# A change to a kernel

A Trainium2 kernel in raw Bass. Each change is traced through the code before it is run; then its result is given, and at the end why.

## The inputs

From the reference program:

~~~python
D_MODEL = 2048
BATCH = 1
SEQ = 256
DEPTH = 1
DEC_BATCH = 8
DEC_SEQ = 8
PAST_LEN = 2048
PAGE_SIZE = 128
SSM_WIDTH = 1024
SSM_GROUP_SIZE = 16
SSM_GROUPS = SSM_WIDTH // SSM_GROUP_SIZE
SSM_STATE = 64
DT_MIN = 0.001
DT_MAX = 0.1
HEAD_DIM = 128
HEADS_PER_GROUP = 4
WINDOWS = (128, 512, 2048)
DILATIONS = (1, 4, 16)
N_DIL_GROUPS = len(WINDOWS)
N_ATTN_HEADS = N_DIL_GROUPS * HEADS_PER_GROUP
QKV_WIDTH = N_ATTN_HEADS * HEAD_DIM
ATTN_OUT_WIDTH = HEADS_PER_GROUP * HEAD_DIM
ATTN_Q_BLOCK = 128
IN_SPLITS = (SSM_WIDTH, SSM_WIDTH + QKV_WIDTH, SSM_WIDTH + 2 * QKV_WIDTH,
             SSM_WIDTH + 3 * QKV_WIDTH, SSM_WIDTH + 3 * QKV_WIDTH + D_MODEL)
IN_WIDTH = SSM_WIDTH + 3 * QKV_WIDTH + 2 * D_MODEL
PEER_HEADS = 8
PEER_N_KEYS = 128
PEER_EXPERTS = PEER_N_KEYS ** 2
PEER_TOPK = 16
PEER_HALF_DIM = 128
PEER_QUERY_DIM = 2 * PEER_HALF_DIM
PEER_TOKEN_BLOCK = 128
DEEPNORM_ALPHA = (2.0 * DEPTH) ** 0.25
DEEPNORM_BETA = (8.0 * DEPTH) ** -0.25
LN_EPS = 1e-5
~~~

The reference program's inputs, by name, type and shape:

~~~text
x_prompt: float32 [1, 256, 2048]
x_sample: float32 [8, 8, 2048]
cache_kv_w128: float32 [8, 128, 2, 4, 128]
cache_kv_w512: float32 [8, 512, 2, 4, 128]
cache_kv_w2048: float32 [8, 2048, 2, 4, 128]
state_ssm: float32 [8, 64, 64, 2]
w_in: float32 [2048, 9728]
ssm_log_dt: float32 [64]
ssm_a_re: float32 [64, 64]
ssm_a_im: float32 [64, 64]
ssm_b_re: float32 [64, 64, 16]
ssm_b_im: float32 [64, 64, 16]
ssm_c_re: float32 [64, 16, 64]
ssm_c_im: float32 [64, 16, 64]
ssm_d: float32 [1024]
ssm_w_glu: float32 [1024, 1024]
w_branch_ssm: float32 [1024, 2048]
w_branch_attn: float32 [512, 2048]
w_out: float32 [2048, 2048]
ln1_g: float32 [2048]
ln1_b: float32 [2048]
peer_w_q: float32 [2048, 2048]
peer_sub_keys_1: float32 [128, 128]
peer_sub_keys_2: float32 [128, 128]
peer_u: float32 [16384, 2048]
peer_v: float32 [16384, 2048]
ln2_g: float32 [2048]
ln2_b: float32 [2048]
~~~

## The kernel

This version passes the check below. Parts that the changes do not touch are left out, as marked.

~~~python
from contextlib import ExitStack, contextmanager
import numpy as np
import concourse.bass as bass
from concourse import mybir
F32 = mybir.dt.float32
I32 = mybir.dt.int32
U32 = mybir.dt.uint32
ALU = mybir.AluOpType
ACT = mybir.ActivationFunctionType
AX = mybir.AxisListType
P = 128
D = 2048
KT = D // P
SEQ = 256
NB, NS = 8, 8
SAMPLE = NB * NS
T = SEQ + SAMPLE
PT = SEQ // P
HALF = D // 2
WS = 1024
QUADS = WS // P
# ... lines 22 to 24 left out
HD = 128
NG, NJ = 3, 4
WINDOWS, DILS = (128, 512, 2048), (1, 4, 16)
NHEAD = NG * NJ
QKV_TILES = 3 * NHEAD
CLASSES = (1, 4, NS)
CBLK = sum(CLASSES)
PAIRS = NJ // 2
# ... lines 33 to 40 left out
PH, PK, PTOP = 8, 128, 16
EXPERTS = PH * PTOP
# ... lines 43 to 54 stand in the diff
ROUND = 1.5 * 2.0 ** 23
TWO_PI_HI = 6.28125
TWO_PI_LO = 2.0 * float(np.pi) - TWO_PI_HI
PI_SAFE = 3.1415925
RING = 4
WSLOT = KT * P
# ... lines 61 to 70 left out
N_X = QUADS + QKV_TILES
# ... lines 72 to 75 left out
A_Q = A_OUT + KT
A_ALL = A_Q + KT
# ... lines 78 to 84 stand in the diff
QPARTS = KT // 2
A_DOTS = [4, 4, 4, 3, 3] + [3, 2] * 5 + [3] + [1] * 12 + [0] * 4
A_ADDS = [0, 0, 0, 2, 2] + [2, 3] * 5 + [2] + [1] * 16
U_TO = [A_PRE + sum(A_DOTS[:i + 1]) for i in range(SLOTS_B)]
# ... lines 89 to 95 stand in the diff
HEAD_EVAC = [max(N_SSM, N_SSM - O_FILL + PER_HEAD * (j + 1)) for j in range(NJ)]
assert HEAD_EVAC[PAIRS - 1] == N_SSM and HEAD_EVAC[-1] == N_X
SLOTS = 12
assert FILLS == SLOTS
# ... lines 100 to 102 left out
        self.eng, self.sem, self.done, self.base, self.i, self.per = eng, sem, 0, 0, None, 0
    def link(self, ins):
        self.done += 1
        ins.then_inc(self.sem, 1)
        if self.i is None:
            self.eng.wait_ge(self.sem, self.done)
        else:
            self.eng.wait_ge(self.sem, self.i * self.per + self.done)
# ... lines 111 to 118 left out
class Region:
    def __init__(self, arena, lo, hi):
        self.arena, self.at, self.hi = arena, lo, hi
    def take(self, *shape):
        n = int(np.prod(shape))
        lo = self.at
        self.at += n + n % 2
        assert self.at <= self.hi, (self.at, self.hi, shape)
        v = self.arena[:, lo:lo + n]
        if len(shape) > 1:
            c = "abcd"[:len(shape)]
            v = v.rearrange(f"p ({' '.join(c)}) -> p {' '.join(c)}", **dict(zip(c[1:], shape[1:])))
        return v
def spread(ap, dim, n):
    shape = list(ap.shape)
    return ap.unsqueeze(dim).to_broadcast(shape[:dim] + [n] + shape[dim:])
def layer_kernel(nc, A, O):
    with ExitStack() as ctx:
        COLS = 53200
        arena = ctx.enter_context(nc.sbuf_tensor("arena", [P, COLS], F32))
        ps = ctx.enter_context(nc.psum_tensor("ps", [P, 8, 512], F32))
        def sem(name):
            return ctx.enter_context(nc.semaphore(name))
        r = Region(arena, 0, COLS)
        xT = r.take(KT, T)
        ring = r.take(RING, WSLOT)
        ident = r.take(P)
        lo_qkv = r.at
        qkv = r.take(QKV_TILES, T)
        lo_g = r.at
# ... lines 149 to 152 left out
        hi_rot = r.at
# ... lines 154 to 160 left out
        lo_m = r.at
# ... lines 162 to 209 left out
        ptn = r.take(NG, SAMPLE)
        osamp = r.take(P)
        assert r.at <= lo_fin
        def at(lo, *shape):
# ... lines 214 to 229 stand in the diff
        lo_h = lo_acc + D
# ... lines 231 to 237 stand in the diff
        hT_a = r.take(KT, SAMPLE)
        q_a = r.take(HALF)
        qT_a = r.take(2 * PAIRED, P)
        x_a = r.take(HALF)
# ... lines 242 to 245 left out
        m_a = r.take(HALF)
        mT_a = r.take(KT, SAMPLE)
        g1_a, b1_a = r.take(HALF), r.take(HALF)
        mT = at(lo_m, KT, SEQ)
# ... lines 250 to 265 stand in the diff
        v16 = r.take(2, PTOP)
        i16 = r.take(2, PTOP)
        if16 = r.take(2, PTOP)
        t16 = r.take(PTOP)
        p16 = r.take(PTOP)
# ... lines 271 to 292 stand in the diff
        x_in = [sem(f"x_in_{c}") for c in range(4)]
        small_in = sem("ssm_small_in")
# ... lines 295 to 297 left out
        idx_ready = sem("expert_indices")
        b_in, c_in = sem("b_in"), sem("c_in")
        bb_ready, bt_done, bt_ready = sem("b_scaled"), sem("b_transposed"), sem("b_staged")
        cc_ready = sem("c_staged")
        bu_ready, bu_free = sem("bu_ready"), sem("bu_free")
        rotx_ready, magx_ready = sem("rotx_ready"), sem("magx_ready")
        h_ready, y_done, fin_done = sem("h_ready"), sem("y_done"), sem("final_copied")
        ypre_ready, g_ready = sem("ypre_ready"), sem("gelu_ready")
# ... lines 306 to 316 left out
        o_done, o_ready = sem("attended"), sem("attention_out")
        os_ready = sem("sample_attention_staged")
        sg_ready, merged = sem("gates_sigmoid"), sem("merged")
        ln_in = sem("ln1_in")
        resid, mean_done, cent, sq_ready, var_done = (
            sem("residual"), sem("mean"), sem("centred"), sem("squared"), sem("variance"))
        rv_ready, rs_ready, nrm, h_done = sem("rv"), sem("rsqrt"), sem("normed"), sem("h_feature")
        qh_ready, psc_done, sx_ready = sem("query_staged"), sem("subkey_scores"), sem("scores_out")
# ... lines 325 to 328 left out
        stat_in, stat_done = sem("half_statistics"), sem("statistics_joined")
        a_sq, a_rt = sem("sample_variance"), sem("sample_rsqrt")
# ... lines 331 to 344 stand in the diff
            eng.sem_inc(passed, 1)
        def slot(k):
            return ring[:, k, :].rearrange("p (k m) -> p k m", m=P)
        block = ctx.enter_context(nc.Block())
        @block.sync
        def _(sp):
            def load(k, src, cols=WSLOT):
                sp.dma_start(ring[:, k, 0:cols], src).then_inc(wsem[k], 16)
# ... lines 353 to 402 left out
            def stream(lo, hi):
                assert (hi - lo) % RING == 0 and lo % RING == 0
                with sp.Fori(0, (hi - lo) // RING) as i:
                    for k in range(RING):
                        sp.wait_ge(used, i * RING + (lo - RING + k + 1))
                        load(k, A["w"][i * RING + (lo + k)])
            stream(N_GLU + RING, N_GLU + A_BS)
            sp.wait_ge(o_ready, 3 * PAIRS)
            for dst, name in ((x_a, "x_halves"), (g1_a, "g1_halves"), (b1_a, "b1_halves")):
                sp.dma_start(dst, A[name]).then_inc(a_in, 16)
            sp.wait_ge(stored, (NJ + 1) * 16)
# ... lines 414 to 420 stand in the diff
                for c in range(2):
                    sp.dma_start(htok_a[hh * SAMPLE:(hh + 1) * SAMPLE, c * HALF:(c + 1) * HALF],
                                 h_a[c * SAMPLE:(c + 1) * SAMPLE, :]).then_inc(packed, 16)
            stream(N_GLU + A_Q + RING, N_B)
            for n in range(N_B, N_MERGE):
                sp.wait_ge(used, n - RING + 1)
# ... lines 427 to 430 left out
            stream(N_MERGE, N_OUT + RING)
# ... lines 432 to 451 stand in the diff
                    ins = pe.matmul(out, lhs(k), rhs(k), start=(k == 0), stop=(k == n - 1))
                return ins
            for n in range(N_PRE):
                pe.wait_ge(wsem[n % RING], 16 * (n // RING + 1))
# ... lines 456 to 463 left out
            def tile(kind, x, parts=(0, 1)):
                m = SSM_AT[kind, x]
                n = N_PRE + m
                if 0 in parts:
                    pe.wait_ge(wsem[n % RING], 16 * (n // RING + 1))
                    pe.wait_ge(evac, n - 1)
                s = slot(n % RING)
                for t in range(min(parts) * KT // 2, (max(parts) + 1) * KT // 2):
                    ins = pe.matmul(ps[:, n % 2, 0:T], s[:, t, :], xT[:, t, :], start=(t == 0), stop=(t == KT - 1))
                if 1 in parts:
                    ins.then_inc(used, 1)
# ... lines 475 to 480 left out
            def b_u(q, j):
# ... lines 482 to 484 left out
                for part in range(2):
                    for i in (j, j + 1):
                        lo = 32 * i
# ... lines 488 to 491 left out
            def c_h(q, j):
# ... lines 493 to 495 left out
                for part in range(2):
                    for i in (j, j + 1):
                        lo = 32 * i
# ... lines 499 to 505 left out
            for q in range(QUADS):
                last = q + 1 == QUADS
                tile("head", 2 * q)
# ... lines 509 to 515 left out
                    tile("head", 2 * q + 1, (0,))
                    b_u(q + 1, 0)
                    tile("head", 2 * q + 1, (1,))
# ... lines 519 to 644 left out
            def halves(bank, lhs, chunk, first):
                for b in range(2):
                    for c in range(2):
                        ins = pe.matmul(ps[c * SAMPLE:(c + 1) * SAMPLE, bank + b, :], lhs,
                                        chunk[:, c * HALF + b * 512:c * HALF + (b + 1) * 512],
                                        start=first, stop=True, skip_group_check=True)
                return ins
# ... lines 652 to 752 left out
            def merge_tile(i, k):
                p = 4 * (k % 2)
                def at(t):
                    n = 3 * k + t
                    pe.wait_ge(wsem[n % RING], i * (3 * 16) + 16 * (N_B // RING + n // RING + 1))
                    return slot(n % RING)
# ... lines 759 to 771 left out
            def add_to_mean(t):
                pe.wait_ge(resid, t + RING + 1)
                return pe.matmul(ps[:, 4, 0:SEQ], onesm, xT[:, t, 0:SEQ], start=(t == 0), stop=(t == KT - 1),
                                 skip_group_check=True)
            pe.wait_ge(ln_in, 2 * 16)
            for t in range(KT):
# ... lines 778 to 780 left out
                matmuls(ps[:, k, 0:SEQ], lambda u: slot(k)[:, u, :], lambda u: mT[:, u, :], KT).then_inc(used, 1)
# ... lines 782 to 786 left out
            for t in range(KT):
                if t % 4 == 0:
# ... lines 789 to 804 stand in the diff
                pe.wait_ge(sx_ready, i * RING + (k + 1))
                for a in range(PT):
                    ins = pe.matmul(ps[:, 2 + p, a * PK:(a + 1) * PK], qh[:, p, a * P:(a + 1) * P],
                                    k12[:, p, :], start=(a == 0), stop=(a == PT - 1), skip_group_check=True)
                ins.then_inc(psc_done, 1)
            with pe.Fori(0, KT // RING) as i:
                for k in range(RING):
                    pe.wait_ge(wsem[k], i * 16 + (16 * (N_OUT // RING) + 16))
                    pe.wait_ge(qh_ready, i * RING + (k + 1))
                    matmuls(ps[:, k % 2, 0:SEQ], lambda t: slot(k)[:, t, :], lambda t: xT[:, t, 0:SEQ],
                            KT).then_inc(used, 1)
# ... lines 816 to 859 stand in the diff
                act.sem_inc(s, n)
            act.wait_ge(small_in, 7 * 16)
            act.activation(s_dt, s_dt, ACT.Exp).then_inc(su_dt, 1)
            act.wait_ge(su_arg, 1)
            act.activation(mag, s_u, ACT.Exp).then_inc(su_act, 1)
# ... lines 865 to 1021 left out
            for i in range(KT):
                act.wait_ge(used, N_B + 3 * i + 2)
                act.wait_ge(merged, i + 1)
                b0 = 4 * (i % 2)
# ... lines 1026 to 1035 left out
            for c in range(4):
                act.wait_ge(cent, c + 1)
                act.activation(sq[:, 4 * c:4 * c + 4, :], xT[:, 4 * c:4 * c + 4, 0:SEQ], ACT.Square).then_inc(sq_ready, 1)
            act.wait_ge(rv_ready, 1)
            act.activation(rs, rv, ACT.Sqrt).then_inc(rs_ready, 1)
            for t in range(KT):
# ... lines 1042 to 1052 stand in the diff
                    act.wait_ge(used, i * RING + (N_OUT + k + 1))
                    act.wait_ge(psc_done, i * RING + (k + 1))
                    act.activation(qh[:, p, :], ps[:, p, 0:SEQ], ACT.Copy).then_inc(qh_ready, 1)
                    act.wait_ge(psc_done, i * RING + (k + 3))
# ... lines 1057 to 1080 stand in the diff
            chain = Chain(pool, poc)
            pool.wait_ge(su_rot, 1)
            def rotation(i, j):
                pool.wait_ge(h_ready, i * PER_QUAD + (j + 1))
# ... lines 1085 to 1138 left out
            def sample_rows(table, e, buf, sem_):
                off = bass.IndirectOffsetOnAxis(eidx_a[:, e:e + 1].bitcast(I32), 0)
# ... lines 1141 to 1145 left out
                sample_rows("peer_u", e, ub[e % URING], usem[e % URING])
            def sample_v(e):
                if e == 0:
                    pool.wait_ge(a_sx, 2)
                if e >= VA:
                    pool.wait_ge(va_used, e - VA + 1)
                sample_rows("peer_v", e, vb[e % VA], vsem[e % VA])
# ... lines 1153 to 1155 left out
            for i in range(SLOTS_B):
                for e in range(U_FROM[i], U_TO[i]):
# ... lines 1158 to 1200 stand in the diff
            TT, TS, STT = dve.tensor_tensor, dve.tensor_scalar, dve.scalar_tensor_tensor
            dve.wait_ge(su_dt, 1)
# ... lines 1203 to 1355 left out
            def refined_root():
                link(TT(lnr[:, 3:4], lnr[:, 2:3], lnr[:, 1:2], ALU.mult))
                link(TT(lnr[:, 3:4], lnr[:, 3:4], lnr[:, 1:2], ALU.mult))
                link(TS(lnr[:, 3:4], lnr[:, 3:4], -0.5, 1.5, ALU.mult, ALU.add))
                link(TT(lnr[:, 1:2], lnr[:, 1:2], lnr[:, 3:4], ALU.mult))
# ... lines 1361 to 1367 left out
            def half_norm(n, f, g, b, bank, out):
                dve.wait_ge(stat_done, n)
                link(dve.tensor_copy(bna, ps[:, bank, 0:2]))
                link(TT(lnr[:, 2:3], bna[:, 0:1], bna[:, 0:1], ALU.mult))
                link(TT(lnr[:, 2:3], bna[:, 1:2], lnr[:, 2:3], ALU.subtract))
                link(TS(lnr[:, 2:3], lnr[:, 2:3], EPS, None, ALU.add))
                dve.reciprocal(lnr[:, 0:1], lnr[:, 2:3]).then_inc(a_sq, 1)
                STT(halved(out), f, bna[:, 0:1], halved(g), ALU.subtract, ALU.mult)
                dve.wait_ge(a_rt, n)
# ... lines 1377 to 1382 stand in the diff
                ins = TT(joined[:, c * SAMPLE:(c + 1) * SAMPLE], ident[:, 0:SAMPLE], ident[:, SAMPLE:P], ALU.add)
            link(ins)
            link(TS(joined, joined, 0.5, None, ALU.mult))
            dve.wait_ge(a_sig, 2)
            dve.wait_ge(used, N_GLU + A_OUT)
# ... lines 1388 to 1391 left out
            dve.wait_ge(used, N_GLU + A_Q)
# ... lines 1393 to 1399 stand in the diff
                    for s in range(2):
                        ins = dve.max(v16[:, s, lo:lo + 8], sc2[:, s, :])
# ... lines 1402 to 1422 left out
                TS(ab[:, 0, :].bitcast(U32), p16.bitcast(U32), 4, None, ALU.logical_shift_right)
                link(TS(ab[:, 1, :].bitcast(U32), p16.bitcast(U32), PTOP - 1, None, ALU.bitwise_and))
                link(dve.tensor_copy(abf, ab.bitcast(U32)))
# ... lines 1426 to 1451 stand in the diff
                    dve.wait_ge(packed, 4 * 16)
                dve.wait_ge(usem[k], 16 * (e // URING + 1))
                dve.tensor_tensor_reduce(ub[k], ub[k], htok_a, 1.0, 0.0, ALU.mult, ALU.add,
                                         act_a[:, e:e + 1]).then_inc(ua_used, 1)
            def sample_add(e):
                if e % PTOP == 0:
                    one = slice(e, e + PTOP)
                    dve.wait_ge(a_gelu, e // PTOP + 1)
                    link(TT(wgt_a[:, one], gel_a[:, one], gate_a[:, one], ALU.mult))
                k = e % VA
                dve.wait_ge(vsem[k], 16 * (e // VA + 1))
                if e:
                    dve.wait_ge(va_used, e)
                    STT(acc_a, vb[k], wgt_a[:, e:e + 1], acc_a, ALU.mult, ALU.add).then_inc(va_used, 1)
                else:
                    TS(acc_a, vb[k], wgt_a[:, 0:1], None, ALU.mult).then_inc(va_used, 1)
            def sample_steps(i):
                if i < PAIRED - 2:
                    sample_topk(i + 2)
# ... lines 1471 to 1477 stand in the diff
                    sample_add(e)
            dve.wait_ge(peer_in, 2 * 16)
# ... lines 1480 to 1500 left out
            dve.reciprocal(rv, var).then_inc(rv_ready, 1)
            dve.wait_ge(rs_ready, 1)
            link(TT(nt, var, rs, ALU.mult))
            link(TT(nt, nt, rs, ALU.mult))
            link(TS(nt, nt, -0.5, 1.5, ALU.mult, ALU.add))
            link(TT(rs, rs, nt, ALU.mult))
# ... lines 1507 to 1592 stand in the diff
    return np.ascontiguousarray(w.reshape(k, P, N // n, n).transpose(2, 1, 0, 3))
def constants():
    f = np.float32
# ... lines 1596 to 1599 left out
    for g, (w, d) in enumerate(zip(WINDOWS, DILS)):
        off = (P + np.arange(P))[:, None] - np.arange(SEQ)[None, :]
        ok = (off >= 0) & (off <= w) & (off % d == 0)
        dist[:, g] = np.where(ok, off, FAR)
        for b in range(NB):
            for i in range(NS):
                row = i % CLASSES[g] + d * np.arange(P)
                off = w + i - row
# ... lines 1608 to 1611 left out
    mask = np.ones((P, T))
    mask[:, SEQ::NS] = 0
# ... lines 1614 to 1620 stand in the diff
        "dist_n": np.tile(dist_n, (2, 1, 1)).astype(f),
    }
def lay_out(x):
# ... lines 1624 to 1627 left out
    u, heads, gs, ga = w[:QUADS], w[QUADS:QUADS + QKV_TILES], w[N_X:N_X + KT], w[N_X + KT:]
# ... lines 1629 to 1638 left out
    lo = WS + 3 * NHEAD * HD
# ... lines 1640 to 1650 left out
    def blocks(re, im):
        both = np.stack([re, im], axis=2).reshape(QUADS, PER_QUAD, 2, 64, 2, 16)
# ... lines 1653 to 1663 left out
    both = np.stack([np.concatenate(ks, axis=3), np.concatenate(vs, axis=3)])
    both = both.reshape(2, PAIRS, 2, 2, CSTEPS, P, CBLK, P).transpose(1, 0, 4, 5, 2, 3, 6, 7)
# ... lines 1666 to 1670 left out
    out["x_halves"] = half_rows(x["x_sample"].reshape(SAMPLE, D))
    for to, name in (("g1", "ln1_g"), ("b1", "ln1_b"), ("g2", "ln2_g"), ("b2", "ln2_b")):
        out[f"{to}_halves"] = half_rows(np.tile(x[name], (SAMPLE, 1)))
# ... lines 1674 to 1679 stand in the diff
    import concourse.bacc as bacc
    from concourse.bass_utils import run_bass_kernel_spmd
    arrays = lay_out({k: np.asarray(v) for k, v in inputs.items()})
    nc = bacc.Bacc("TRN2", target_bir_lowering=False, num_devices=1)
    A = {k: nc.dram_tensor(f"in_{k}", v.shape, F32, kind="ExternalInput").ap() for k, v in arrays.items()}
    O = {k: nc.dram_tensor(f"out_{k}", s, F32, kind="ExternalOutput").ap() for k, s in OUTS.items()}
# ... lines 1686 to 1693 left out
~~~

## The check

Each version is built for the chip and then run in the instruction-level simulator with its race detector on. The run must end, and the outputs must be finite and agree with the reference within bounds. A version can fail by a data race, a semaphore race, a deadlock, NaN or inf, wrong values, a read of memory that it has not written, or a refusal by the build. The simulator fills memory that was never written with NaN and refuses most reads of bytes that still belong to an earlier tile.

## Change 1, to the kernel above

~~~diff
--- before.py
+++ after.py
@@ -43,12 +43,15 @@
 HEADS = PT * PH
 PAIRED = PH // 2
 EA = PAIRED * PTOP
-LAG = 2
-AHEAD = 24
-ROWS = HEADS * PTOP
-DIAGS = 4
-URING, VRING = 4, 8
+URING = 4
 VA = 4
+SLABS = PK
+EARLY = 80
+GROUP = 4
+GROUPS = SEQ // GROUP
+GRING = 4
+SBANKS = 4
+VPAIRS = PK // 2
 ALPHA = 2.0 ** 0.25
 EPS = 1e-5
 NEG = -3.0e38
@@ -78,7 +81,10 @@
 N_B = N_GLU + A_ALL
 N_MERGE = N_B + 3 * KT
 N_OUT = N_MERGE + KT
-N_ALL = N_OUT + KT
+N_U = N_OUT + KT
+N_V = N_U + SLABS
+N_ALL = N_V + 2 * VPAIRS
+assert N_U % RING == 0 and N_V % RING == 0
 assert N_GLU % RING == 0 and A_ALL % RING == 0
 SLOTS_B = 2 * KT
 A_PRE = 6
@@ -89,7 +95,9 @@
 V_TO = [sum(A_ADDS[:i + 1]) for i in range(SLOTS_B)]
 U_FROM, V_FROM = [A_PRE] + U_TO[:-1], [0] + V_TO[:-1]
 assert U_TO[-1] == EA and V_TO[-1] <= EA
-LATE = 9
+S_FINAL, S_STAT = 6, 12
+GATES_T = (30, 54)
+Y_SAMPLE = 60
 HEAD_DOTTED = [next(i for i in range(SLOTS_B) if U_TO[i] >= (h + 1) * PTOP) for h in range(PAIRED)]
 assert all(V_TO[i] <= PTOP * sum(d < i for d in HEAD_DOTTED) for i in range(SLOTS_B))
 FILLS = N_X - N_SSM
@@ -214,16 +222,13 @@
             return Region(arena, lo, COLS).take(*shape)
         segs = [lo_qkv + (PER_HEAD * j + 1) * T for j in range(NJ)]
         ub = [at(lo, D) for lo in segs]
-        diag = at(segs[0] + D, DIAGS, P)
         qh = at(segs[1] + D, 2, SEQ)
         r = Region(arena, segs[2] + D, segs[2] + 8 * T)
         k12 = r.take(2, PK)
-        adiag = r.take(P)
         joined = r.take(P)
         r = Region(arena, segs[3] + D, segs[3] + 8 * T)
         pairs = r.take(SAMPLE)
         onesm = r.take(P)
-        iota = r.take(PTOP)
         ln1 = r.take(2, KT)
         lo_v = lo_a
         lo_acc = lo_v + (VA - 1) * D
@@ -231,7 +236,7 @@
         lo_m = lo_h + D
         lo_gg = lo_m + 2 * D
         assert lo_gg + D == hi_rot
-        vb = [at(lo_g, D)] + [at(lo_v + k * D, D) for k in range(VA - 1)] + [at(k * D, D) for k in range(VRING - VA)]
+        vb = [at(lo_g, D)] + [at(lo_v + k * D, D) for k in range(VA - 1)]
         acc_a, htok_a = at(lo_acc, D), at(lo_h, D)
         r = Region(arena, lo_v, lo_acc)
         y_a, h_a = r.take(HALF), r.take(HALF)
@@ -250,16 +255,12 @@
         sq = mT
         r = Region(arena, lo_m, lo_gg)
         g2_a, b2_a, yt_a = r.take(HALF), r.take(HALF), r.take(HALF)
-        yt = at(lo_m, D)
-        g2, b2 = at(lo_acc, D), at(lo_h, D)
         r = Region(arena, lo_gg, hi_rot)
         gsg = r.take(2, 2, SEQ)
         gp = r.take(2, 2, SEQ)
-        htok = [at(hi_rot, D), at(lo_gg, D)]
         lo_sx = hi_rot + QUADS * T
         sx = at(lo_sx, PT, 2 * PH, PK)
         sx_a = at(lo_sx, 2 * PAIRED, PK)
-        quarter = at(lo_sx, 512)
         r = Region(arena, lo_sx + HALF, lo_sx + D)
         var, rv, rs, nt = (r.take(SEQ) for _ in range(4))
         r = Region(arena, lo_sx + PT * 2 * PH * PK, COLS)
@@ -271,22 +272,31 @@
         ab = r.take(2, PTOP)
         abf = r.take(2, PTOP)
         e12 = r.take(2, PTOP)
-        gsum = r.take(PAIRED)
-        gsum_b, ginv = r.take(HEADS), r.take(1)
+        gsum = r.take(PH)
         oh = r.take(2, PTOP, PTOP)
         cand = r.take(PTOP, PTOP)
         sc2 = r.take(2, PK)
-        eidx = r.take(PT, EXPERTS)
-        gate = r.take(PT, EXPERTS)
-        idxs = r.take(2, 2, 8)
-        act_ = r.take(2 * PTOP)
-        gel = r.take(HEADS, PTOP)
-        wgt = r.take(PTOP)
+        picks = r.take(PT, 3, EXPERTS)
         eidx_a, gate_a, act_a, gel_a, wgt_a = (r.take(EA) for _ in range(5))
         bns = r.take(4, 6)
         bna = r.take(2)
         bnx = r.take(2)
         lnr = r.take(4)
+        numbers = r.take(PK)
+        iota = numbers[:, 0:PTOP]
+        adiag = r.take(P)
+        wt = at(lo_qkv, SLABS, SEQ)
+        assert lo_qkv + SLABS * SEQ <= lo_sx
+        r = Region(arena, lo_sx, lo_sx + PT * 2 * PH * PK)
+        picksT = r.take(3, SEQ)
+        hot1 = r.take(GRING, GROUP, EARLY)
+        hot2 = r.take(GRING, GROUP, PK)
+        r = Region(arena, lo_sx, lo_sx + PT * 2 * PH * PK)
+        bns_p = r.take(PT, 4, 6)
+        bna_p = r.take(PT, 2)
+        lnr_p = r.take(4, PT)
+        g2, b2 = at(0, D), at(D, D)
+        yt = [at(lo_qkv + a * D, D) for a in range(PT)]
         wsem = [sem(f"weights_{k}") for k in range(RING)]
         used = sem("tile_multiplied")
         evac = sem("tile_evacuated")
@@ -331,14 +341,14 @@
         a_idx, a_gelu, a_summed = sem("sample_indices"), sem("sample_gelu"), sem("sample_summed")
         ua_used, va_used, a_f, l2a_in, ya_ready = (
             sem("sample_u_used"), sem("sample_v_used"), sem("sample_f"), sem("sample_ln2_in"), sem("sample_y"))
-        ht_done, ht_ready = sem("h_transposed"), sem("h_token_major")
         peer_in = sem("peer_small_in")
         gd_ready, ge_ready = sem("gate_diff"), sem("gate_exp")
+        picked, picks_done, picks_ready = sem("picks_normed"), sem("picks_transposed"), sem("picks_staged")
+        slab_done = sem("slab_gelu")
+        hot_ready, gate_done, gated = sem("one_hots"), sem("gates_spread"), sem("slabs_gated")
+        residual_in = sem("residual_turned")
         usem = [sem(f"u_rows_{k}") for k in range(URING)]
-        vsem = [sem(f"v_rows_{k}") for k in range(VRING)]
-        u_used, v_used2 = sem("u_rows_used"), sem("v_rows_used")
-        gelu_ready, dg_ready = sem("expert_gelu"), sem("diagonals")
-        quarter_used, quarter_done = sem("quarter_rows_used"), sem("quarter_added")
+        vsem = [sem(f"v_rows_{k}") for k in range(VA)]
         l2_in, l2_sq, y_ready, y_out = sem("ln2_in"), sem("ln2_sqrt"), sem("y_ready"), sem("y_out")
         passed = sem("waits_passed")
         def hold(eng):
@@ -414,7 +424,7 @@
             sp.dma_start(ln1, A["ln1"]).then_inc(ln_in, 16)
             sp.dma_start(onesm, A["ones"]).then_inc(ln_in, 16)
             sp.dma_start(k12, A["sub_keys"]).then_inc(peer_in, 16)
-            sp.dma_start(iota, A["iota"]).then_inc(peer_in, 16)
+            sp.dma_start(numbers, A["numbers"]).then_inc(peer_in, 16)
             stream(N_GLU + A_BS, N_GLU + A_Q + RING)
             sp.wait_ge(a_h, 1)
             for hh in range(2):
@@ -432,20 +442,32 @@
             sp.wait_ge(h_done, KT)
             sp.dma_start(g2_a, A["g2_halves"]).then_inc(l2a_in, 16)
             sp.dma_start(b2_a, A["b2_halves"]).then_inc(l2a_in, 16)
-            stream(N_OUT + RING, N_ALL)
+            stream(N_OUT + RING, N_U)
+            def slabs(lo, hi):
+                with sp.Fori(0, (hi - lo) // RING) as i:
+                    for k in range(RING):
+                        sp.wait_ge(used, i * RING + (N_U + lo - RING + k + 1))
+                        load(k, A["peer_ut"][i * RING + (lo + k)])
+            slabs(0, Y_SAMPLE)
             sp.wait_ge(ya_ready, 1)
             for c in range(2):
                 sp.dma_start(O["y"][SEQ:T, c * HALF:(c + 1) * HALF],
                              yt_a[c * SAMPLE:(c + 1) * SAMPLE, :]).then_inc(y_out, 16)
+            slabs(Y_SAMPLE, SLABS)
+            with sp.Fori(0, 2 * VPAIRS // RING) as i:
+                for k in range(RING):
+                    sp.wait_ge(used, i * RING + (N_V - RING + k + 1))
+                    load(k, A["peer_vt"][i * RING + k])
+            sp.wait_ge(residual_in, 2)
             sp.dma_start(g2, A["ln2"][0]).then_inc(l2_in, 16)
             sp.dma_start(b2, A["ln2"][1]).then_inc(l2_in, 16)
             for a in range(PT):
                 sp.wait_ge(y_ready, a + 1)
-                sp.dma_start(O["y"][a * P:(a + 1) * P, :], yt).then_inc(y_out, 16)
+                sp.dma_start(O["y"][a * P:(a + 1) * P, :], yt[a]).then_inc(y_out, 16)
             sp.wait_ge(y_out, (2 + PT) * 16)
         @block.tensor
         def _(pe):
-            for s, n in ((y_done, 2), (psc_done, 2), (v_used2, VRING), (bt_done, 1), (bu_ready, 1)):
+            for s, n in ((y_done, 2), (psc_done, 2), (bt_done, 1), (bu_ready, 1)):
                 pe.sem_inc(s, n)
             def matmuls(out, lhs, rhs, n, skip=False):
                 for k in range(n):
@@ -789,16 +811,7 @@
                     pe.wait_ge(sq_ready, t // 4 + 1)
                 ins = pe.matmul(ps[:, 5, 0:SEQ], onesm, sq[:, t, :], start=(t == 0), stop=(t == KT - 1))
             ins.then_inc(var_done, 1)
-            for q in range(4):
-                pe.wait_ge(h_done, 4 * (q + 1))
-                for a in range(PT):
-                    n = PT * q + a
-                    if n >= 4:
-                        pe.wait_ge(ht_ready, n - 3)
-                    for t in range(4):
-                        ins = pe.transpose(ps[:, 4 + n % 4, t * P:(t + 1) * P],
-                                           xT[:, 4 * q + t, a * P:(a + 1) * P], ident)
-                    ins.then_inc(ht_done, 1)
+            pe.wait_ge(h_done, KT)
             def subkey_scores(i, k):
                 p = k % 2
                 pe.wait_ge(qh_ready, i * RING + (k + 3))
@@ -816,44 +829,71 @@
                     if k:
                         subkey_scores(i, k - 1)
                 subkey_scores(i, RING - 1)
-            pe.wait_ge(ht_ready, 4 * PT)
-            pe.wait_ge(a_summed, 1)
-            halves(4, adiag[0:SAMPLE, 0:SAMPLE], htok_a[0:SAMPLE, :], True)
-            halves(4, pairs, acc_a, False).then_inc(a_f, 1)
-            for a in range(PT):
-                b0 = 4 * a
-                if a == 0:
-                    pe.wait_ge(sx_ready, KT + 2)
-                else:
-                    pe.wait_ge(ya_ready, 1)
-                for q in range(4):
-                    pe.matmul(ps[:, b0 + q, :], adiag, htok[a][:, q * 512:(q + 1) * 512],
-                              start=True, stop=False, skip_group_check=True)
-                def head(h, first, blocks):
-                    for e in range(PTOP):
-                        n = first + e
-                        v = e % VRING
-                        pe.wait_ge(vsem[v], h * (16 * PTOP // VRING) + (16 * (n // VRING + 1) + (16 * EA // VA if v < VA else 0)))
-                        pe.wait_ge(dg_ready, h * PTOP + (n + 2))
-                        hold(pe)
-                        for q in range(blocks):
-                            ins = pe.matmul(ps[:, b0 + q, :], diag[:, e % DIAGS, :], vb[v][:, q * 512:(q + 1) * 512],
-                                            start=False, stop=True, skip_group_check=True)
-                        ins.then_inc(v_used2, 1)
-                if a == 0:
-                    with pe.Fori(0, PH - 1) as h:
-                        head(h, 0, 4)
-                    pe.wait_ge(stat_in, 2)
-                    pe.matmul(ps[:, 6, 0:2], joined, bnx, start=True, stop=True).then_inc(stat_done, 1)
-                    head(0, (PH - 1) * PTOP, 4)
-                else:
-                    with pe.Fori(0, PH - LAG) as h:
-                        head(h, EXPERTS, 4)
-                    with pe.Fori(0, LAG) as h:
-                        head(h, EXPERTS + (PH - LAG) * PTOP, 3)
-                    pe.wait_ge(quarter_used, VRING + LAG * PTOP)
-                    pe.matmul(ps[:, b0 + 3, :], ident, quarter, start=False, stop=True,
-                              skip_group_check=True).then_inc(quarter_done, 1)
+            def sample_summed():
+                pe.wait_ge(a_summed, 1)
+                halves(4, adiag[0:SAMPLE, 0:SAMPLE], htok_a[0:SAMPLE, :], True)
+                halves(4, pairs, acc_a, False).then_inc(a_f, 1)
+            def sample_joined():
+                pe.wait_ge(stat_in, 2)
+                pe.matmul(ps[:, 6, 0:2], joined, bnx, start=True, stop=True).then_inc(stat_done, 1)
+            def picks_turned(a):
+                pe.wait_ge(picked, a + 1)
+                for v in range(3):
+                    ins = pe.transpose(ps[:, 7, v * P:(v + 1) * P], picks[:, a, v, :], ident)
+                ins.then_inc(picks_done, 1)
+            def spread_gates(x):
+                n = EARLY if x < GROUPS else SLABS - EARLY
+                pe.wait_ge(hot_ready, x + 1)
+                if x >= SBANKS:
+                    pe.wait_ge(gated, x - SBANKS + 1)
+                for j in range(GROUP):
+                    ins = pe.matmul(ps[:, 4 + x % SBANKS, j * n:(j + 1) * n], hot2[:, x % GRING, j, :],
+                                    hot1[:, x % GRING, j, 0:n], start=(j == 0), stop=(j == GROUP - 1),
+                                    skip_group_check=True)
+                ins.then_inc(gate_done, 1)
+            for c in range(SLABS):
+                k = c % RING
+                pe.wait_ge(wsem[k], 16 * ((N_U + c) // RING + 1))
+                if c >= SBANKS:
+                    pe.wait_ge(slab_done, c - SBANKS + 1)
+                matmuls(ps[:, c % SBANKS, 0:SEQ], lambda t: slot(k)[:, t, :], lambda t: xT[:, t, 0:SEQ],
+                        KT).then_inc(used, 1)
+                if c == S_FINAL:
+                    sample_summed()
+                if c == S_STAT:
+                    sample_joined()
+                if c in GATES_T:
+                    picks_turned(GATES_T.index(c))
+                if c >= EARLY:
+                    for x in range(2 * (c - EARLY), min(2 * (c - EARLY) + 2, GROUPS)):
+                        spread_gates(x)
+            for s in range(2):
+                for a in range(PT):
+                    for q in range(2):
+                        b = 4 * s + 2 * a + q
+                        if s == 0:
+                            pe.wait_ge(slab_done, SLABS - SBANKS + b + 1)
+                        for t in range(4):
+                            kt = 8 * s + 4 * q + t
+                            ins = pe.matmul(ps[:, b, t * P:(t + 1) * P], xT[:, kt, a * P:(a + 1) * P], adiag,
+                                            start=(t == 0), stop=False, skip_group_check=True)
+                ins.then_inc(residual_in, 1)
+                for m in range(VPAIRS):
+                    n = N_V + s * VPAIRS + m
+                    k = n % RING
+                    pe.wait_ge(wsem[k], 16 * (n // RING + 1))
+                    if s == 0:
+                        pe.wait_ge(gated, GROUPS if 2 * m < EARLY else 2 * GROUPS)
+                    for cc in range(2):
+                        for a in range(PT):
+                            for q in range(2):
+                                ins = pe.matmul(ps[:, 4 * s + 2 * a + q, :], wt[:, 2 * m + cc, a * P:(a + 1) * P],
+                                                ring[:, k, cc * HALF + q * 512:cc * HALF + (q + 1) * 512],
+                                                start=False, stop=True, skip_group_check=True)
+                    ins.then_inc(used, 1)
+                    if s == 0:
+                        for x in range(GROUPS + 2 * m, min(GROUPS + 2 * m + 2, 2 * GROUPS)):
+                            spread_gates(x)
         @block.scalar
         def _(act):
             for s, n in ((qh_ready, 2), (sx_ready, 2), (bt_ready, 1), (g_ready, 1)):
@@ -1042,11 +1082,6 @@
                 act.wait_ge(nrm, t // 4 + 1)
                 act.activation(xT[:, t, 0:SEQ], xT[:, t, 0:SEQ], ACT.Identity, bias=ln1[:, 1, t:t + 1],
                                scale=ln1[:, 0, t:t + 1]).then_inc(h_done, 1)
-            for q in range(4):
-                for a in range(PT):
-                    n = PT * q + a
-                    act.wait_ge(ht_done, n + 1)
-                    act.activation(htok[a][:, q * 512:(q + 1) * 512], ps[:, 4 + n % 4, :], ACT.Copy).then_inc(ht_ready, 1)
             with act.Fori(0, KT // RING) as i:
                 for k in range(RING):
                     p = k % 2
@@ -1057,24 +1092,27 @@
                     hold(act)
                     act.activation(sx[:, :, i * RING + k, :],
                                    ps[:, 2 + p, 0:PT * PK].rearrange("p (a k) -> p a k", a=PT), ACT.Copy).then_inc(sx_ready, 1)
-            gates_of = gate.rearrange("p a (h k) -> p (a h) k", k=PTOP)
-            def head_gelu(h):
-                one = gates_of[:, h, :]
-                act.wait_ge(idx_ready, h + 1)
-                act.activation(one, one, ACT.Exp, accum_out=gsum_b[:, h:h + 1]).then_inc(ge_ready, 1)
-                act.wait_ge(u_used, (h + 1) * PTOP + URING)
-                lo = h % 2 * PTOP
-                act.activation(gel[:, h, :], act_[:, lo:lo + PTOP], ACT.Gelu_apprx_tanh).then_inc(gelu_ready, 1)
-            def norm_sqrt(a):
-                act.wait_ge(l2_sq, a + 1)
-                act.activation(lnr[:, 1:2], lnr[:, 0:1], ACT.Sqrt).then_inc(rs_ready, 1)
-            for h in range(HEADS):
-                head_gelu(h)
-                if h == PH - 1:
+            def picks_exp(a):
+                act.wait_ge(idx_ready, PH * (a + 1))
+                act.activation(picks[:, a, 2, :], picks[:, a, 2, :], ACT.Exp).then_inc(ge_ready, 1)
+            def stage_picks(a):
+                act.wait_ge(picks_done, a + 1)
+                act.activation(picksT[:, :, a * P:(a + 1) * P], ps[:, 7, 0:3 * P].rearrange("p (v t) -> p v t", v=3),
+                               ACT.Copy).then_inc(picks_ready, 1)
+            for c in range(SLABS):
+                act.wait_ge(used, N_U + c + 1)
+                if c == Y_SAMPLE:
+                    act.wait_ge(y_out, 2 * 16)
+                act.activation(wt[:, c, :], ps[:, c % SBANKS, 0:SEQ], ACT.Gelu_apprx_tanh).then_inc(slab_done, 1)
+                if c == S_STAT:
                     sample_root(2)
-                if h == PH:
-                    norm_sqrt(0)
-            norm_sqrt(1)
+                for a in range(PT):
+                    if c == GATES_T[a] - 6:
+                        picks_exp(a)
+                    if c == GATES_T[a]:
+                        stage_picks(a)
+            act.wait_ge(l2_sq, 1)
+            act.activation(lnr_p[:, 1, :], lnr_p[:, 0, :], ACT.Sqrt).then_inc(rs_ready, 1)
         @block.gpsimd
         def _(pool):
             pool.sem_inc(fin_done, 2)
@@ -1158,43 +1196,11 @@
                     sample_u(e)
                 for e in range(V_FROM[i], V_TO[i]):
                     sample_v(e)
-            columns = eidx.rearrange("p a e -> p (a e)")
-            def prompt_rows(table, n, buf, sem_):
-                off = bass.IndirectOffsetOnAxis(columns[:, n:n + 1].bitcast(I32), 0)
-                pool.indirect_dma_start(buf, None, A[table], off).then_inc(sem_, 16)
-            def u_row(n):
-                if n % PTOP == 0:
-                    pool.wait_ge(idx_ready, n // PTOP + 1)
-                pool.wait_ge(u_used, n + 1)
-                prompt_rows("peer_u", n, ub[n % URING], usem[n % URING])
-            def v_row(n):
-                pool.wait_ge(v_used2, n + 1)
-                last = n - (HEADS - LAG) * PTOP
-                if last >= VRING:
-                    pool.wait_ge(quarter_used, last + 1)
-                prompt_rows("peer_v", n, vb[n % VRING], vsem[n % VRING])
-            late = EA - LATE
-            for e in range(V_TO[-1], late + VA):
+            for e in range(V_TO[-1], EA):
                 sample_v(e)
-            pool.wait_ge(ua_used, EA)
-            for n in range(URING):
-                u_row(n)
-            for e in range(late + VA, EA):
-                sample_v(e)
-                u_row(URING + e - late - VA)
-            for n in range(URING + EA - late - VA, AHEAD):
-                u_row(n)
-            pool.wait_ge(va_used, EA)
-            pool.wait_ge(used, N_ALL)
-            pool.wait_ge(ht_done, 4 * PT)
-            for n in range(ROWS):
-                if n + AHEAD < ROWS:
-                    u_row(n + AHEAD)
-                v_row(n)
         @block.vector
         def _(dve):
-            for s, n in ((bu_free, 2), (h_ready, 2), (merged, 2), (resid, RING), (u_used, URING),
-                         (ypre_ready, 1), (dg_ready, 1)):
+            for s, n in ((bu_free, 2), (h_ready, 2), (merged, 2), (resid, RING), (ypre_ready, 1)):
                 dve.sem_inc(s, n)
             chain = Chain(dve, dvc)
             link = chain.link
@@ -1377,6 +1383,7 @@
                 refined_root()
                 return STT(out, out, lnr[:, 1:2], b, ALU.mult, ALU.add)
             dve.wait_ge(stored, (NJ + 1) * 16)
+            dve.wait_ge(o_ready, 3 * PAIRS)
             TT(pairs, ident[:, 0:SAMPLE], ident[:, SAMPLE:P], ALU.add)
             TS(adiag, ident, ALPHA, None, ALU.mult)
             for c in range(2):
@@ -1393,7 +1400,7 @@
             link(STT(halved(y_a), halved(x_a), ALPHA, ps[:, 2:4, :], ALU.mult, ALU.add))
             half_stats(halved(y_a))
             half_norm(1, halved(y_a), g1_a, b1_a, 4, h_a).then_inc(a_h, 1)
-            def topk_head(scores_, gate_, eidx_, ready):
+            def topk_head(scores_, gate_, pick):
                 link(dve.tensor_copy(sc2, scores_))
                 hold(dve)
                 for lo in (0, 8):
@@ -1426,26 +1433,25 @@
                 io = spread(spread(iota, 1, PTOP), 1, 2)
                 link(TT(oh, spread(abf, 3, PTOP), io, ALU.is_equal))
                 link(TT(oh, oh, spread(if16, 2, PTOP), ALU.mult))
-                link(dve.tensor_reduce(e12, oh, AX.X, ALU.add))
-                STT(eidx_.bitcast(I32), e12[:, 0, :], float(PK), e12[:, 1, :], ALU.mult, ALU.add).then_inc(ready, 1)
-            TOPK_LINKS = 14
+                return dve.tensor_reduce(pick, oh, AX.X, ALU.add)
             def gates(gate_, heads, n):
                 dve.wait_ge(ge_ready, n)
                 gv = gate_.rearrange("p (h k) -> p h k", h=heads)
                 gs = gsum[:, 0:heads]
                 link(dve.tensor_reduce(gs, gv, AX.X, ALU.add))
                 link(dve.reciprocal(gs, gs))
-                link(TT(gv, gv, spread(gs, 2, PTOP), ALU.mult))
-            heads_of = sx.rearrange("p a s k -> p (a s) k")
-            gflat = gate.rearrange("p a e -> p (a e)")
-            eflat = eidx.rearrange("p a e -> p (a e)")
+                return TT(gv, gv, spread(gs, 2, PTOP), ALU.mult)
             def tile_topk(h):
-                topk_head(heads_of[:, bass.ds(h * 2, 2), :], gflat[:, bass.ds(h * PTOP, PTOP)],
-                          eflat[:, bass.ds(h * PTOP, PTOP)], idx_ready)
+                a, one = h // PH, slice(h % PH * PTOP, (h % PH + 1) * PTOP)
+                dve.wait_ge(sx_ready, 2 * (h % PH) + 4)
+                topk_head(sx[:, a, 2 * (h % PH):2 * (h % PH) + 2, :], picks[:, a, 2, one],
+                          picks[:, a, 0:2, one]).then_inc(idx_ready, 1)
             def sample_topk(h):
                 dve.wait_ge(a_sx, h // 2 + 1)
                 one = slice(h * PTOP, (h + 1) * PTOP)
-                topk_head(sx_a[:, 2 * h:2 * h + 2, :], gate_a[:, one], eidx_a[:, one], a_idx)
+                link(topk_head(sx_a[:, 2 * h:2 * h + 2, :], gate_a[:, one], e12))
+                STT(eidx_a[:, one].bitcast(I32), e12[:, 0, :], float(PK), e12[:, 1, :], ALU.mult,
+                    ALU.add).then_inc(a_idx, 1)
             def sample_dot(e):
                 k = e % URING
                 if e == 0:
@@ -1471,7 +1477,7 @@
                 if i == PAIRED - 3:
                     dve.sem_inc(gd_ready, 1)
                 if i == PAIRED - 2:
-                    gates(gate_a, PAIRED, 1)
+                    link(gates(gate_a, PAIRED, 1))
                 for e in range(U_FROM[i], U_TO[i]):
                     sample_dot(e)
                 for e in range(V_FROM[i], V_TO[i]):
@@ -1507,86 +1513,82 @@
             for c in range(4):
                 part = xT[:, 4 * c:4 * c + 4, 0:SEQ]
                 TT(part, part, spread(rs, 1, 4), ALU.mult).then_inc(nrm, 1)
-            def dot(n):
-                k = n % URING
-                if n % PTOP == 0 and n >= 2 * PTOP:
-                    dve.wait_ge(gelu_ready, n // PTOP - 1)
-                dve.wait_ge(usem[k], 16 * ((EA + n) // URING + 1))
-                place = n % (2 * PTOP)
-                dve.tensor_tensor_reduce(ub[k], ub[k], htok[n // EXPERTS], 1.0, 0.0, ALU.mult,
-                                         ALU.add, act_[:, place:place + 1]).then_inc(u_used, 1)
-            def weights(h):
-                dve.wait_ge(ge_ready, h + 2)
-                link(dve.reciprocal(ginv, gsum_b[:, h:h + 1]))
-                dve.wait_ge(gelu_ready, h + 1)
-                dve.wait_ge(dg_ready, h * PTOP + 1)
-                link(STT(wgt, gel[:, h, :], ginv, gflat[:, h * PTOP:(h + 1) * PTOP], ALU.mult, ALU.mult))
-            def diagonal(n):
-                dve.wait_ge(v_used2, n + 1 + VRING - DIAGS)
-                e = n % PTOP
-                TS(diag[:, n % DIAGS, :], ident, wgt[:, e:e + 1], None, ALU.mult).then_inc(dg_ready, 1)
-            def add_quarter(n):
-                v, e = n % VRING, n % PTOP
-                dve.wait_ge(vsem[v], 16 * (n // VRING + 1) + (16 * EA // VA if v < VA else 0))
-                dve.wait_ge(quarter_used, n - (HEADS - LAG) * PTOP + VRING)
-                STT(quarter, vb[v][:, 3 * 512:], wgt[:, e:e + 1], quarter, ALU.mult, ALU.add).then_inc(quarter_used, 1)
-            for e in range(V_TO[-1], EA - LATE):
+            for e in range(V_TO[-1], EA):
                 sample_add(e)
-            dve.wait_ge(sx_ready, 4)
-            tile_topk(0)
-            for n in range(LATE):
-                sample_add(EA - LATE + n)
-                dot(n)
             dve.wait_ge(va_used, EA)
             dve.sem_inc(a_summed, 1)
-            dve.wait_ge(sx_ready, 6)
-            tile_topk(1)
-            for n in range(LATE, AHEAD):
-                dot(n)
-            dve.wait_ge(sx_ready, KT + 2)
-            def second_norm(a):
-                f = ps[:, 4 * a:4 * a + 4, :]
-                dve.wait_ge(v_used2, VRING + EXPERTS * (a + 1))
-                for q in range(4):
-                    ins = dve.bn_stats(bns[:, q, :], f[:, q, :])
-                link(ins)
-                link(dve.bn_aggr(bna, bns.rearrange("p a b -> p (a b)")))
-                link(TS(lnr[:, 2:3], bna[:, 1:2], EPS, None, ALU.add))
-                dve.reciprocal(lnr[:, 0:1], lnr[:, 2:3]).then_inc(l2_sq, 1)
-                dve.wait_ge(l2_in, 2 * 16)
-                dve.wait_ge(y_out, 16 * (2 + a))
-                y4, g4 = (v.rearrange("p (q n) -> p q n", q=4) for v in (yt, g2))
-                STT(y4, f, bna[:, 0:1], g4, ALU.subtract, ALU.mult)
-                dve.wait_ge(rs_ready, a + 2)
-                refined_root()
-                STT(yt, yt, lnr[:, 1:2], b2, ALU.mult, ALU.add).then_inc(y_ready, 1)
             sample_f = ps[:, 4:6, :]
-            for h in range(HEADS):
-                if h == PH - 1:
+            for h in range(PH):
+                tile_topk(h)
+                if h == 1:
                     dve.wait_ge(a_f, 1)
                     half_stats(sample_f)
-                if h == HEADS - LAG:
-                    dve.wait_ge(idx_ready, HEADS)
-                    dve.memset(quarter, 0.0).then_inc(quarter_used, VRING)
-                if h > HEADS - LAG:
-                    dve.wait_ge(quarter_used, (h - (HEADS - LAG)) * PTOP + VRING)
-                weights(h)
-                for e in range(PTOP):
-                    n = h * PTOP + e
-                    if e == 1 and h + 2 < HEADS:
-                        tile_topk(h + 2)
-                    if n + AHEAD < ROWS:
-                        dot(n + AHEAD)
-                    diagonal(n)
-                    if h >= HEADS - LAG:
-                        add_quarter(n)
-                    if h == PH - 1 and e == 4:
-                        dve.wait_ge(l2a_in, 2 * 16)
-                        half_norm(2, sample_f, g2_a, b2_a, 6, yt_a).then_inc(ya_ready, 1)
-                    if h == PH and e == 4:
-                        second_norm(0)
-            dve.wait_ge(quarter_done, 1)
-            second_norm(1)
+                if h == 4:
+                    dve.wait_ge(l2a_in, 2 * 16)
+                    half_norm(2, sample_f, g2_a, b2_a, 6, yt_a).then_inc(ya_ready, 1)
+            tile_topk(PH)
+            gates(picks[:, 0, 2, :], PH, 2).then_inc(picked, 1)
+            for h in range(PH + 1, HEADS):
+                tile_topk(h)
+            gates(picks[:, 1, 2, :], PH, 3).then_inc(picked, 1)
+            def one_hots(x):
+                lo, hi = (0, EARLY) if x < GROUPS else (EARLY, SLABS)
+                t = x % GROUPS * GROUP
+                if x >= GRING:
+                    dve.wait_ge(gate_done, x - GRING + 1)
+                first = picksT[:, 0, t:t + GROUP]
+                TT(hot1[:, x % GRING, :, 0:hi - lo], spread(numbers[:, lo:hi], 1, GROUP), spread(first, 2, hi - lo),
+                   ALU.is_equal)
+                for j in range(GROUP):
+                    ins = TS(hot2[:, x % GRING, j, :], numbers, picksT[:, 1, t + j:t + j + 1],
+                             picksT[:, 2, t + j:t + j + 1], ALU.is_equal, ALU.mult)
+                ins.then_inc(hot_ready, 1)
+            def gate_slabs(x):
+                lo, hi = (0, EARLY) if x < GROUPS else (EARLY, SLABS)
+                t = x % GROUPS * GROUP
+                dve.wait_ge(gate_done, x + 1)
+                dve.wait_ge(slab_done, hi)
+                w_ = wt[:, lo:hi, t:t + GROUP]
+                g_ = ps[:, 4 + x % SBANKS, 0:GROUP * (hi - lo)].rearrange("p (j c) -> p c j", j=GROUP)
+                TT(w_, w_, g_, ALU.mult).then_inc(gated, 1)
+            dve.wait_ge(picks_ready, PT)
+            for x in range(2 * GROUPS):
+                one_hots(x)
+                if x >= 2:
+                    gate_slabs(x - 2)
+            for x in range(2 * GROUPS - 2, 2 * GROUPS):
+                gate_slabs(x)
+            def block_stats(s):
+                for a in range(PT):
+                    for q in range(2):
+                        ins = dve.bn_stats(bns_p[:, a, 2 * s + q, :], ps[:, 4 * s + 2 * a + q, :])
+                return ins
+            dve.wait_ge(used, N_V + VPAIRS)
+            block_stats(0)
+            dve.wait_ge(used, N_ALL)
+            link(block_stats(1))
+            for a in range(PT):
+                ins = dve.bn_aggr(bna_p[:, a, :], bns_p[:, a].rearrange("p a b -> p (a b)"))
+            link(ins)
+            link(TS(lnr_p[:, 2, :], bna_p[:, :, 1], EPS, None, ALU.add))
+            dve.reciprocal(lnr_p[:, 0, :], lnr_p[:, 2, :]).then_inc(l2_sq, 1)
+            dve.wait_ge(l2_in, 2 * 16)
+            def centred(a):
+                for s in range(2):
+                    f = ps[:, 4 * s + 2 * a:4 * s + 2 * a + 2, :]
+                    y2, g_ = (v[:, s * HALF:(s + 1) * HALF].rearrange("p (q n) -> p q n", q=2) for v in (yt[a], g2))
+                    ins = STT(y2, f, bna_p[:, a, 0:1], g_, ALU.subtract, ALU.mult)
+                return ins
+            centred(0)
+            dve.wait_ge(rs_ready, 2)
+            link(TT(lnr_p[:, 3, :], lnr_p[:, 2, :], lnr_p[:, 1, :], ALU.mult))
+            link(TT(lnr_p[:, 3, :], lnr_p[:, 3, :], lnr_p[:, 1, :], ALU.mult))
+            link(TS(lnr_p[:, 3, :], lnr_p[:, 3, :], -0.5, 1.5, ALU.mult, ALU.add))
+            link(TT(lnr_p[:, 1, :], lnr_p[:, 1, :], lnr_p[:, 3, :], ALU.mult))
+            for a in range(PT):
+                if a:
+                    link(centred(a))
+                STT(yt[a], yt[a], lnr_p[:, 1, a:a + 1], b2, ALU.mult, ALU.add).then_inc(y_ready, 1)
 def tiles_of(w, k, n):
     K, N = w.shape
     assert K == k * P
@@ -1614,7 +1616,7 @@
     mask[:, 0] = 0
     return {
         "ident": np.eye(P, dtype=f), "ones": np.full((P, P), 1.0 / D, f), "mask": mask.astype(f),
-        "iota": np.tile(np.arange(PTOP, dtype=f), (P, 1)),
+        "numbers": np.tile(np.arange(PK, dtype=f), (P, 1)),
         "slopes": np.tile(slopes.reshape(NG, NJ).T.astype(f)[None], (P, 1, 1)),
         "slopes_s": np.repeat(slopes.reshape(NG, PAIRS, 2).transpose(2, 1, 0), SAMPLE, axis=0).astype(f),
         "dist": dist.astype(f), "dist_c": np.tile(dist_c, (2, 1, 1)).astype(f),
@@ -1674,6 +1676,8 @@
     out["ln2"] = np.stack([np.tile(x["ln2_g"], (P, 1)), np.tile(x["ln2_b"], (P, 1))])
     out["sub_keys"] = np.stack([x["peer_sub_keys_1"].T, x["peer_sub_keys_2"].T], axis=1)
     out["peer_u"], out["peer_v"] = x["peer_u"], x["peer_v"]
+    out["peer_ut"] = x["peer_u"].reshape(SLABS, PK, KT, P).transpose(0, 3, 2, 1).reshape(SLABS, P, WSLOT)
+    out["peer_vt"] = x["peer_v"].reshape(VPAIRS, 2, PK, 2, HALF).transpose(3, 0, 2, 1, 4).reshape(2 * VPAIRS, PK, 2 * HALF)
     return {k: np.ascontiguousarray(v) for k, v in out.items()}
 OUTS = {"y": (T, D), "kv": (P, 2 * NHEAD, T), "ssm": (P, STILES, 2, NFIN)}
 def kernel(**inputs):
~~~

### Trace

1. The diff in order.
 - Constants: SLABS=128, EARLY=80, GROUP=4, GROUPS=64, GRING=4, SBANKS=4, VPAIRS=64. N_U=N_OUT+16, N_V=N_U+128, N_ALL=N_V+128.
 - SBUF: `diag`, `htok`, `quarter`, `eidx` and `gate` go. `picks`, `numbers`, `wt`, `picksT`, `hot1`, `hot2`, the `_p` statistics and two `yt` come; `g2`, `b2` move onto `xT`.
 - Semaphores: `picked`, `picks_*`, `slab_done`, `hot_ready`, `gate_done`, `gated`, `residual_in` are new. `ht_*`, `v_used2`, `dg_ready`, `quarter_*` and others go.
 - SP streams `peer_ut`, then `peer_vt`, then g2/b2.
 - PE: the h transposes and diagonal products are replaced by slab products in banks 0-3, gate spreads in banks 4-7, and V products in all eight.
 - ScalarE: gelu per slab, exp of picks, staging of picksT. GpSimd loses the prompt gathers. VectorE gets one-hots, gating and a joint norm.
 - Host: `numbers`, `peer_ut`, `peer_vt`.

2. Mathematics of the slabs. `peer_ut` is [slab, p, kt, expert], so `slot(k)[:, t, :]` is [feature, expert] and slab c gives [expert, token]. The index is first*128+second, so slab c is the first index. The spread multiplies `hot2` [pick, second] by `hot1` [pick, first]. A bank holds 4*80=320 or 4*48=192 columns, under 512. `start=(j == 0)` clears the bank's bits, and later j find them clear and overwrite, as the Trainium skill's PSUM page states. The arithmetic holds.

3. Space of the overlay at lo_sx: picksT 768, hot1 4*4*80=1280, hot2 4*4*128=2048, total 4096, which equals PT*2*PH*PK. Does picksT overwrite live scores? It covers columns 0..767, in sx of a=0. `stage_picks(0)` follows `picked` 1, issued after `tile_topk(8)`, so heads 0..7 are read. hot2 lies on a=1 and is written after `picks_ready` 2, behind all topk. Closed.

4. `wt` from lo_qkv over old buffers. Sample sums read `acc_a`, `pairs` and `htok_a` at c=6, and `joined` at c=12. With slabs of 256 columns, these buffers lie above column 8000 of wt, beyond slab 31, for any head stride near nine tiles; the exact `PER_HEAD` is left out. ScalarE's gelu of slab c waits `used, N_U + c + 1`, behind those PE instructions. `yt_a` is guarded at c=60 by `act.wait_ge(y_out, 2 * 16)`, since lo_m lies far above slab 60. The wt end against lo_sx is asserted; the end of the last region against COLS cannot be formed from the printed lines.

5. Deadlock around c=12, 24 and 60. PE c=6 needs `a_summed`, from VectorE before `tile_topk(0)`. VectorE h=1 needs `a_f` and gives `stat_in`; PE c=12 gives `stat_done`. ScalarE at c=12 posts slab_done 13 and then waits on the root input, which VectorE gives at h=4. ScalarE c=24 needs idx_ready 8, and heads 5..7 need no PE slab. SP waits `ya_ready` after slab 59's load; slab 60 loads after it, then ScalarE waits for the stores. No cycle.

6. Gates: x=0 at c=80 needs hot_ready 1; VectorE issues `one_hots(x)` then `gate_slabs(x-2)`. x=4 needs gated 1, which needs slab_done 80, already due. At m=0, `gated` 64 needs gate_slabs(63), issued after one_hots(65), which waits gate_done 62. x=127 falls at m=31, and m=40 waits gated 128. The s=1 residual writes banks 4-7 after that. Consistent.

7. Ring: slab c load waits used N_U+c-3, and V loads likewise from N_V-3. The residual s=0 in bank b waits slab_done 125+b, which is slab 124+b in that bank. g2 and b2 on xT wait residual_in 2, after the last PE read of xT.

8. Banks 0-3 at the entry to the slab loop. Who last reads them? The query phase puts tile t in bank t%2 and scores in bank 2+t%2. ScalarE copies `ps[:, 2 + p, 0:PT * PK]` to `sx` with `.then_inc(sx_ready, 1)`. `sx_ready` starts at 2. Last trip i=3, k=3: `pe.wait_ge(sx_ready, i * RING + (k + 1))` is 16, so score copies 0..13 are finished. `qh_ready` is awaited at 12+6=18, so all 16 query copies are finished, and banks 0 and 1 are free.

9. Bank 2 holds scores t=14. ScalarE issues copy 14 before query copy 15, and its queue is strict FIFO by the Trainium skill's PSUM page. That FIFO statement concerns the queue; waits on `used` and `psc_done` stand between them. Weak but probably enough.

10. Bank 3 holds scores t=15. PE writes them in `subkey_scores(i, RING - 1)` and raises psc_done to 18. ScalarE waits `psc_done, i * RING + (k + 3)` = 18 and only then reads bank 3, raising sx_ready to 18. PE meanwhile enters `for c in range(SLABS)`. At c=3 the waits are `wsem[k]` and, only `if c >= SBANKS`, slab_done, so c=3 has just wsem[3]. It writes `ps[:, 3, 0:SEQ]`, the same 256 columns.

11. Does wsem[3] carry the order? SP's load of slab 3 waits used N_U-4+3+1=N_U, which query product 15 raises; that says nothing of ScalarE's copy. SP's other earlier waits here are `h_done` and `used`. PE at c=0..2 waits only wsem. The first wait reaching past copy 15 is slab_done 1 at c=4, one slab late. The removed line `pe.wait_ge(sx_ready, KT + 2)`, value 18, was exactly this guard; the new code has no substitute on PE. ScalarE's read of bank 3 and PE's write are unordered.

12. Weighing. The pair in step 10 is unordered on every schedule, though three slabs of 16 products usually separate the two in time. A detector that follows semaphores reports it, and the Trainium skill says to guard PSUM by bank and quadrant. It comes before any gate or V work. The other places traced close. Forecast: a data race on PSUM bank 3 between the last score copy and slab 3. The remaining doubt is whether the detector judges by order or by time.

Verdict before the run: it fails with a data race (chance of passing: 14 in 100).

### Result

The version failed with a data race.

~~~text
PsumBankConflict: PSUM bank conflict (core 0): PE WRITE(ps) and the earlier Activation READ(ps) both use PSUM bank 3, partitions 0-31, and nothing orders them: the earlier instruction is Activation instruction #253 and engine PE is only synchronized with Activation instructions through #252.
Prior Instruction I-9001 : ACT Activation out=[dt.float32@arena_set:R[Activation_tmp_8999][[53200, 128], [2048, 2], [1, 128]]] in=[dt.float32@ps_set+1536:[[4096, 128], [1, 256]], 0, 1, 0] func=ActivationFunctionType.Copy  update:S[scores_out]++1
Current Instruction I-4124 :  PE Matmult wait:S[weights_3]>=832 out=[dt.float32@ps_set+1536:[[4096, 128], [1, 256]]] in=[dt.float32@arena_set:[[53200, 128], [1, 256]], dt.float32@arena_set+11264:[[53200, 128], [1, 128]]] start_tensor_calc=True stop_tensor_calc=False tile_size=(128, 128) tile_position=(0, 0) 
~~~

## Trying a fix

Steps 10 and 11 found it: ScalarE's #253 reads score tile 15 from bank 3 and raises `scores_out`; slab 3's first product, waiting only on `weights_3`, overwrites it. PE is ordered through #252. A repair must restore PE's wait for `sx_ready` 18, before the slab loop.

~~~diff
--- before.py
+++ after.py
@@ -830,4 +830,5 @@
                         subkey_scores(i, k - 1)
                 subkey_scores(i, RING - 1)
+            pe.wait_ge(sx_ready, KT + 2)
             def sample_summed():
                 pe.wait_ge(a_summed, 1)
~~~

`sx_ready` begins at 2 and gains one per score copy, so `KT + 2` is reached only after all sixteen, bank 3's included. The last copy needs `psc_done` 18, which PE raises before the new wait, so no cycle arises and no space changes. The run stopped at slab 3, so the gate spreads, V products and final norm have not been checked; their bank handovers trace as ordered, but left-out lines leave some doubt. Chance of passing: 82 in 100.

The patched version passed the check.

The run confirms that the wait for `sx_ready` 18 orders the last score copy before slab 3, and that no second fault shows in the check; the patched version was not run on a chip. The patch cures the fault and keeps the whole change. It orders slightly more than the fault needs: slabs 0 to 2 also wait, though the slab loop first writes bank 3 at c=3. A wait there would suffice, so the try was too strict in saying that the wait must stand before the slab loop.

## Why change 1 failed

The deciding rule is the one that step 12 cites: guard PSUM with semaphores by bank and quadrant, since a collision corrupts data. Before the change, `pe.wait_ge(sx_ready, KT + 2)` stood ahead of the first writes to banks 0-3 after the query phase; it went with the diagonal block. In PE's program order 48 matmuls stand between the last score product and slab 3, but no wait makes ScalarE's copy finish before slab 3; harm on a chip is possible and was not tried.

The trace in hindsight. Steps 10 and 11 decided it, and they hold. Step 9, "Weak but probably enough", was left as a guess about copy 14. It can be settled by counting: copy 14 precedes query copy 15 on ScalarE, and PE has awaited `qh_ready` 18, so bank 2 was already ordered. The step 12 doubt is settled too: the checker judges by order, not by time. Step 4 rested on the left-out `PER_HEAD`. The steps named no second fault, and the patched version showed none.

To carry over. When a block is deleted and new writes take over its PSUM banks, list each wait that went with it and check, for every bank reused, that the writing engine is still ordered after the last access by another engine, for example by a wait for that access or, as for bank 2 here, by a wait for a later compute instruction of the same engine. Count the semaphore's initial value.
